# A change to a kernel

A Trainium2 kernel in Tile. Each change is traced through the code before it is run; then its result is given, and at the end why.

## The inputs

From the reference program:

~~~python
D_MODEL = 1024
BATCH = 1
SEQ = 1024
DEPTH = 1
HEAD_DIM = 64
DIL_GROUPS = ((128, 1), (512, 4), (2048, 16))
N_DIL_GROUPS = 3
A_HEADS_PER_GROUP = 4
A_HEADS = N_DIL_GROUPS * A_HEADS_PER_GROUP
A_WIDTH = A_HEADS * HEAD_DIM
A_OUT = A_HEADS_PER_GROUP * HEAD_DIM
SB_HEADS = 8
SB_WIDTH = SB_HEADS * HEAD_DIM
BLOCK = 128
ROPE_THETA = 10000.0
MEM_LEN = 256
X_HEADS = 4
X_HEAD_DIM = 128
X_WIDTH = X_HEADS * X_HEAD_DIM
D_FF = ((8 * D_MODEL // 3 + 127) // 128) * 128
CONV_WIDTH = 3
EPS = 1e-6
IN_COLS = 3 * A_WIDTH + 3 * SB_WIDTH + 2 * D_MODEL
kernel_name = "hybrid_dilated_stickbreak_gated_block"
_drawn_inputs = setup_inputs
def setup_inputs(seed: int = 0) -> dict:
    key = jax.random.key(seed)
    ks = jax.random.split(key, 20)
    f32 = jnp.float32
    def w(k, shape, fan_in):
        return jax.random.normal(k, shape, f32) * (fan_in ** -0.5)
    def gain(k, shape):
        return 1.0 + 0.02 * jax.random.normal(k, shape, f32)
    L = DEPTH
    return {
        "x": jax.random.normal(ks[0], (BATCH, SEQ, D_MODEL), f32),
        "mem": jax.random.normal(ks[1], (BATCH, MEM_LEN, D_MODEL), f32),
        "ln_mix_g": gain(ks[2], (L, D_MODEL)),
        "w_in": w(ks[3], (L, D_MODEL, IN_COLS), D_MODEL),
        "b_gate": 0.02 * jax.random.normal(ks[4], (L, 2 * D_MODEL), f32),
        "w_branch_a": w(ks[5], (L, A_OUT, D_MODEL), A_OUT),
        "w_branch_b": w(ks[6], (L, SB_WIDTH, D_MODEL), SB_WIDTH),
        "w_out": w(ks[7], (L, D_MODEL, D_MODEL), D_MODEL),
        "ln_x_g": gain(ks[8], (L, D_MODEL)),
        "ln_mem_g": gain(ks[9], (L, D_MODEL)),
        "w_xq": w(ks[10], (L, D_MODEL, X_WIDTH), D_MODEL),
        "w_xkv": w(ks[11], (L, D_MODEL, 2 * X_WIDTH), D_MODEL),
        "w_xo": w(ks[12], (L, X_WIDTH, D_MODEL), X_WIDTH),
        "ln_ffn_g": gain(ks[13], (L, D_MODEL)),
        "w_up": w(ks[14], (L, D_MODEL, 2 * D_FF), D_MODEL),
        "conv_w": w(ks[15], (L, CONV_WIDTH, 2 * D_FF), CONV_WIDTH),
        "conv_b": 0.02 * jax.random.normal(ks[16], (L, 2 * D_FF), f32),
        "w_down": w(ks[17], (L, D_FF, D_MODEL), D_FF),
        "ln_f_g": gain(ks[18], (D_MODEL,)),
    }
def setup_inputs(seed=0):
    import zlib
    import numpy as np
    out = dict(_drawn_inputs(seed))
    spreads = {}
    factors = {'ln_mix_g': 5.767,
     'b_gate': 8.0,
     'ln_x_g': 8.0,
     'ln_mem_g': 8.0,
     'ln_ffn_g': 3.783,
     'conv_b': 3.973,
     'ln_f_g': 2.902}
    for name, (base, spread) in spreads.items():
        noise = np.random.default_rng([zlib.crc32(name.encode()), seed]).standard_normal(out[name].shape)
        drawn = base * np.exp(spread * noise) if base else spread * noise
        out[name] = __import__('jax').numpy.asarray(drawn.astype(out[name].dtype))
    for name, factor in factors.items():
        out[name] = (out[name] * factor).astype(out[name].dtype)
    return out
~~~

## The kernel

This version passes the check below. Parts that the changes do not touch are left out, as marked.

~~~python
from contextlib import ExitStack
import concourse.bass as bass
import concourse.tile as tile
from concourse import mybir
from concourse._compat import with_exitstack
F32 = mybir.dt.float32
F32R = mybir.dt.float32r
AF = mybir.ActivationFunctionType
ALU = mybir.AluOpType
PSUM = bass.MemoryType.PSUM
DRAM = bass.MemoryType.DRAM
P = 128
T = 1024
D = 1024
NK = D // P
HT = 512
MEM = 256
EPS = 1e-6
NEG = -1.0e30
DIL = (1, 4, 16)
NA = 6
NS = 4
# ... lines 23 to 47 stand in the diff
        raw = bp.tile([P, n], F32, tag="wr", name="wr", bufs=3)
        nc.sync.dma_start(raw, dram)
        return raw
    def split(raw):
        n = raw.shape[1]
        hi = bp.tile([P, n], F32R, tag="wh", name="wh", bufs=4)
        lo = bp.tile([P, n], F32R, tag="wl", name="wl", bufs=4)
# ... lines 55 to 62 stand in the diff
        hi = bp.tile([P, NK, HT], F32R, tag="a2h", name="a2h", bufs=2)
        lo = bp.tile([P, NK, HT], F32R, tag="a2l", name="a2l", bufs=2)
        return hi, lo
    def mm3(ps, wl, rl, first, last):
        (wh, wo), (rh, ro) = wl, rl
        nc.tensor.matmul(ps, wh, rh, start=first, stop=False)
        nc.tensor.matmul(ps, wh, ro, start=False, stop=False)
        nc.tensor.matmul(ps, wo, rh, start=False, stop=last)
    def hilo(hi, lo, ps, scale=None):
        if scale is None:
            nc.scalar.activation(hi, ps, AF.Copy)
            nc.vector.tensor_tensor(lo, ps, f(hi), op=ALU.subtract)
# ... lines 75 to 87 stand in the diff
            tp = pp.tile([P, 512], F32, tag="tr", name="trg", bufs=2)
            for i, xn in enumerate(xns):
# ... lines 90 to 100 stand in the diff
    cst = ap.tile([P, 512], F32, name="cst")
# ... lines 102 to 149 stand in the diff
            for h in range(2):
                for kk in range(4):
# ... lines 152 to 165 stand in the diff
            if dil == 1:
                nc.scalar.activation(xs[:, h * HT:(h + 1) * HT], ps[h], AF.Copy)
            else:
                nc.scalar.activation(xs.rearrange("p (r l) -> p r l", r=dil)[:, :, h * n:(h + 1) * n],
# ... lines 170 to 201 stand in the diff
        if g not in tab:
            c = ap.tile([P, T], F32, tag="cos", name="cos")
# ... lines 204 to 209 stand in the diff
        for b in range(4):
            o = (b ^ 1) * 32
            nc.gpsimd.dma_start(xw[b * 32:(b + 1) * 32], xs[o:o + 32])
        nc.vector.tensor_tensor(xs, xs, c, op=ALU.mult)
        nc.gpsimd.tensor_tensor(xw, xw, s, op=ALU.mult)
        nc.vector.tensor_tensor(xs, xs, xw, op=ALU.add)
        return xs
    pairs = {}
    def proj_pair(p):
        st = pairs[p] = {}
        dil = DIL[p // 2] if p < NA else 1
        jq, jk, jv = (p, 6 + p, 12 + p) if p < NA else (18 + p - NA, 22 + p - NA, 26 + p - NA)
        def do_q():
            xs = evac_perm(jq, dil)
            if p < NA:
# ... lines 225 to 290 stand in the diff
            t = t4 * 4 + q
            c = ap.tile([P, 3, 2, OW], F32, tag="kg", name="cmb", bufs=4)
            nc.gpsimd.dma_start(c.rearrange("p a b c -> p (a b c)"), o_d[t * P:(t + 1) * P, :])
            m = c[:, :, :, 128:130]
            l = c[:, :, :, 130:132]
            w = ap.tile([P, 8, 2, 2], F32, tag="cw", name="cw", bufs=2)
# ... lines 297 to 300 left out
            for g in range(3):
                nc.vector.tensor_tensor(e[:, g], m[:, g], mx, op=ALU.subtract)
            nc.scalar.activation(e.rearrange("p a b c -> p (a b c)"), e.rearrange("p a b c -> p (a b c)"), AF.Exp,
                                 scale=0.125)
            el = w[:, 4:7]
            for g in range(3):
                nc.vector.tensor_tensor(el[:, g], e[:, g], l[:, g], op=ALU.mult)
# ... lines 308 to 314 stand in the diff
                dst = y if g == 0 else ys
                for b in range(2):
                    nc.vector.tensor_tensor(dst[:, b], c[:, g, b, 0:128].rearrange("p (h d) -> p h d", h=2),
                                            e[:, g, b].unsqueeze(2).to_broadcast([P, 2, 64]), op=ALU.mult)
                if g:
                    nc.vector.tensor_tensor(y, y, ys, op=ALU.add)
            for b in range(2):
                nc.tensor.transpose(tps[b][:, q * P:(q + 1) * P], y[:, b].rearrange("p h d -> p (h d)"), ident)
        for b in range(2):
            ye = ap.tile([P, 512], F32, tag="at", name="ye", bufs=4)
            nc.scalar.activation(ye, tps[b], AF.Copy)
            nc.gpsimd.dma_start(yt_d[b, :, t4 * HT:(t4 + 1) * HT], ye)
    av_cur = {}
    def sb_unit(p, i):
        st = pairs[p]
        L = P * (i + 1)
        if i % 4 == 0:
            av_cur[p] = pp.tile([P, 512], F32, tag="av", name="avs", bufs=1)
        av = av_cur[p]
# ... lines 334 to 353 stand in the diff
            at = []
            for b0 in range(0, i + 1, 4):
                nb = min(4, i + 1 - b0)
                tp = pp.tile([P, 512], F32, tag="tr", name="tra", bufs=2)
                for b in range(nb):
                    nc.tensor.transpose(tp[:, b * P:(b + 1) * P], gg[:, (b0 + b) * P:(b0 + b + 1) * P], ident)
                s = ap.tile([P, 512], F32, tag="at", name="at", bufs=4)
# ... lines 361 to 363 left out
        for b in range(i + 1):
            for a in range(2):
                nc.tensor.matmul(av[a * 64:(a + 1) * 64, (i % 4) * P:(i % 4 + 1) * P],
                                 st["v"][:, b, a * 64:(a + 1) * 64], ats[a][b // 4][:, (b % 4) * P:(b % 4 + 1) * P],
                                 start=b == 0, stop=b == i)
        if i % 4 == 3:
            ye = ap.tile([P, 512], F32, tag="at", name="ye", bufs=4)
            nc.vector.tensor_copy(ye, av)
# ... lines 372 to 382 stand in the diff
            gemms.append((gate, (gates.pop(0),)))
        nu, ngm = len(units), len(gemms)
        if p == NA + NS - 1:
            ngm = TAIL_MIX
        k = 0
        for u, (fn, a) in enumerate(units):
# ... lines 389 to 395 left out
    def quad(name):
        return [pp.tile([P, HT], F32, tag="mm", name=name, bufs=3) for _ in range(3)] + [
            pp.tile([P, HT], F32, tag="av", name=name, bufs=1)]
    def tok_gemm(th, ch, nkg, wdram, lhs, done):
        ps = quad("mmt")
        for kg in range(nkg):
            ws = list(wchunks(wdram[ch, kg]))
            lh = [lhs(2 * kg + kk) for kk in range(2)]
            for t in range(4):
                ts_ = slice(t * P, (t + 1) * P)
                for kk in range(2):
                    lhi, llo = lh[kk]
# ... lines 408 to 430 stand in the diff
    merged = [act2(), act2()]
    for m in range(NK):
        gs = []
# ... lines 434 to 440 stand in the diff
            ws += [(wh[:, c:c + P], wl[:, c:c + P]) for c in range(0, wh.shape[1], P)]
        for th in range(2):
            hs = slice(th * HT, (th + 1) * HT)
            pa = pp.tile([P, HT], F32, tag="mm", name="pa", bufs=3)
            pbr = pp.tile([P, HT], F32, tag="mm", name="pbr", bufs=3)
            for j in range(6):
                yh, yl = yT[j]
# ... lines 448 to 450 left out
            nc.vector.tensor_tensor(gb, pbr, gb, op=ALU.mult)
            nc.vector.tensor_tensor(ga, ga, gb, op=ALU.add)
            hilo(merged[th][0][:, m], merged[th][1][:, m], ga)
    sa.close()
    hpool = ctx.enter_context(tc.tile_pool(name="hpool", bufs=1))
    h = []
    for t in range(8):
# ... lines 458 to 466 stand in the diff
            tok_gemm(th, ch, 4, w_out, lambda k: (hi[:, k], lo[:, k]), residual)
    def feat_gemm(ps, dram, n2):
        for k0, wh, wl in wchunks(dram):
# ... lines 470 to 512 stand in the diff
            for mt in range(2):
                vs = slice(hd * P, (hd + 1) * P)
                mm3(av, (VM[0][:, mt, vs], VM[1][:, mt, vs]), pl[mt], mt == 0, mt == 1)
            o.append(pair_tile("o"))
            hilo(*o[hd], av)
        for hp in range(2):
            for t in range(4):
                soft(hp, t)
            for e in range(2):
                read(hp, e)
        return o
# ... lines 524 to 556 stand in the diff
                    nc.gpsimd.tensor_copy(u[:, 0:2], carry[:, j])
                nc.scalar.activation(u[:, 2:], ps, AF.Copy)
                cw = V_CW + 3 * j
                nc.scalar.activation(y, ps, AF.Identity, scale=vec[:, cw + 2:cw + 3], bias=vec[:, V_CB + j:V_CB + j + 1])
                if th == 0:
                    nc.gpsimd.tensor_copy(carry[:, j], u[:, HT:HT + 2])
                nc.vector.scalar_tensor_tensor(y, u[:, 1:HT + 1], vec[:, cw + 1:cw + 2], y, op0=ALU.mult, op1=ALU.add)
# ... lines 564 to 591 stand in the diff
    inv = (1.0 / (np.float32(10000.0) ** (np.arange(half, dtype=np.float32) * np.float32(2.0 / 64)))).astype(np.float32)
    ang = np.arange(T, dtype=np.float32)[:, None] * inv[None, :]
    cos, sin = np.cos(ang).astype(np.float32), np.sin(ang).astype(np.float32)
    c = np.concatenate([cos, cos, cos, cos], 1).T
    s = np.concatenate([-sin, sin, -sin, sin], 1).T
    tabs = np.stack([np.stack([a.reshape(P, T // d, d).transpose(0, 2, 1).reshape(P, T) for a in (c, s)]) for d in DIL])
# ... lines 598 to 600 left out
    band = np.where((dist >= 0) & (dist <= P), 0.0, NEG)
    k = np.arange(P)[None, :]
    bd = np.where((a >= k) & (a // 64 == k // 64), 0.0, NEG)
    st = np.where(k < a, 0.0, NEG)
    consts = np.concatenate([np.eye(P), band, bd, st], 1).astype(np.float32)
    return np.ascontiguousarray(tabs.astype(np.float32)), np.ascontiguousarray(consts)
def _lay_out(i):
# ... lines 608 to 613 left out
    def tok(w):
        k, n = w.shape
        return c(w.reshape(k // 256, 2, P, n // HT, HT).transpose(3, 0, 2, 1, 4).reshape(n // HT, k // 256, P, 1024))
    def col(v):
        return v.reshape(-1, P).T
    w_in = feat(a["w_in"][0])
    w_br = c(np.concatenate([feat(a["w_branch_a"][0]), feat(a["w_branch_b"][0])], 2))
    cw = a["conv_w"][0].reshape(3, 2 * NF, P).transpose(2, 1, 0).reshape(P, -1)
    vecs = c(np.concatenate([col(a["ln_mix_g"][0]), col(a["ln_x_g"][0]), col(a["ln_mem_g"][0]), col(a["ln_ffn_g"][0]),
                             col(a["b_gate"][0]), col(a["conv_b"][0]), cw], 1))
# ... lines 624 to 630 stand in the diff
    }
def _program(arrays):
    import concourse.bacc as _bacc
    import concourse.tile as _tile
    from concourse import mybir as _mybir
    nc = _bacc.Bacc("TRN2", target_bir_lowering=False, num_devices=1)
    args = [nc.dram_tensor(f"in_{n}_dram", a.shape, _mybir.dt.from_np(a.dtype), kind="ExternalInput").ap()
            for n, a in arrays.items()]
    args.append(nc.dram_tensor("out_0_dram", (T, D), F32, kind="ExternalOutput").ap())
    with _tile.TileContext(nc, schedule_with_timeline_sim=True) as tc:
# ... lines 641 to 648 left out
~~~

## The check

Each version is built for the chip and then run in the instruction-level simulator with its race detector on. The run must end, and the outputs must be finite and agree with the reference within bounds. A version can fail by a data race, a semaphore race, a deadlock, NaN or inf, wrong values, a read of memory that it has not written, or a refusal by the build. The simulator fills memory that was never written with NaN and refuses most reads of bytes that still belong to an earlier tile. Tile gives a tile its slot at its first write; tiles of one tag take their slots in the order in which the code first writes them, while other ready work may be reordered; a deadlock over slots is found when the kernel is built.

## Change 1, to the kernel above

~~~diff
--- before.py
+++ after.py
@@ -23,25 +23,27 @@
 DFF = 2816
 NF = DFF // P
 OW = 132
-GATES = (0, 0, 0, 0, 0, 0, 1, 1, 1)
+NST = 11
+NOST = 5
+CPOS = 8
+GATES = (0, 0, 0, 0, 0, 0, 0, 1, 1)
 TAIL_MIX = 4
 V_MIX, V_X, V_MEM, V_FFN, V_BG, V_CB, V_CW, V_N = 0, 8, 16, 24, 32, 48, 92, 224
 @with_exitstack
-def hybrid_layer(ctx: ExitStack, tc: tile.TileContext, x, mem, w_in, w_br, w_out, w_xq, w_xk, w_xv, w_xo, w_up,
+def hybrid_layer(ctx: ExitStack, tc: tile.TileContext, x, xT, mem, memT, w_in, w_br, w_out, w_xq, w_xk, w_xv, w_xo, w_up,
                  w_down, vecs, ln_f, consts, tabs, out):
     nc = tc.nc
     cp = ctx.enter_context(tc.tile_pool(name="cp", bufs=1))
     dp = ctx.enter_context(tc.tile_pool(name="dp", bufs=1, space=DRAM))
     bp = ctx.enter_context(tc.tile_pool(name="bp", bufs=1))
     pp = ctx.enter_context(tc.tile_pool(name="pp", bufs=1, space=PSUM))
-    skv = ExitStack()
-    kvp = skv.enter_context(tc.tile_pool(name="kvp", bufs=1, side="right"))
     ident = cp.tile([P, P], F32, name="ident")
     vec = cp.tile([P, V_N], F32, name="vec")
-    neghalf = cp.tile([P, 1], F32, name="neghalf")
+    neghalf = cp.tile([P, 8], F32, name="neghalf")
     ga_d = dp.tile([16, P, T], F32, name="ga_d")
     yt_d = dp.tile([6, P, T], F32, name="yt_d")
     o_d = dp.tile([T, NA * OW], F32, name="o_d")
+    rs_d = dp.tile([T], F32, name="rs_d")
     def f(ap):
         return ap.bitcast(F32)
     def raw_w(dram, n=1024):
@@ -55,8 +57,8 @@
         nc.scalar.activation(hi, raw, AF.Copy)
         nc.vector.tensor_tensor(lo, raw, f(hi), op=ALU.subtract)
         return hi, lo
-    def wchunks(dram, n=1024):
-        raw = raw_w(dram, n)
+    def wchunks(dram, n=1024, raw=None):
+        raw = raw_w(dram, n) if raw is None else raw
         for c in range(0, n, 512):
             yield (c // P, ) + split(raw[:, c:min(n, c + 512)])
     def act2():
@@ -75,13 +77,8 @@
         else:
             nc.scalar.activation(hi, ps, AF.Copy, scale=scale)
             nc.vector.scalar_tensor_tensor(lo, ps, scale, f(hi), op0=ALU.mult, op1=ALU.subtract)
-    def rstd_of(xt, junk):
-        ss = bp.tile([P, 1], F32, tag="ss", name="ss", bufs=4)
-        nc.scalar.activation(junk, xt, AF.Square, accum_out=ss)
-        nc.vector.tensor_scalar(ss, ss, 1.0 / D, EPS, op0=ALU.mult, op1=ALU.add)
-        rs = bp.tile([P, 1], F32, tag="rs", name="rs", bufs=4)
-        nc.gpsimd.tensor_tensor(rs, ss, neghalf, op=ALU.pow)
-        return rs
+    def rstd(ss, n=1):
+        nc.gpsimd.tensor_tensor(ss, ss, neghalf[:, :n], op=ALU.pow)
     def transpose_gain(xns, dst, gain):
         n = len(xns)
         for k in range(NK):
@@ -90,11 +87,11 @@
                 nc.tensor.transpose(tp[:, i * P:(i + 1) * P], xn[:, k * P:(k + 1) * P], ident)
             hi, lo = dst(k)
             hilo(hi, lo, tp[:, :n * P], vec[:, gain + k:gain + k + 1])
-    def normed(xt, junk, dst=None):
-        rs = rstd_of(xt, junk)
-        dst = xt if dst is None else dst
-        nc.vector.tensor_scalar(dst, xt, rs, None, op0=ALU.mult)
-        return dst
+    def row_bcast(cols, n):
+        tp = pp.tile([P, 512], F32, tag="tr", name="trr", bufs=2)
+        for i in range(n):
+            nc.tensor.transpose(tp[:, i * P:(i + 1) * P], cols[:, i:i + 1].to_broadcast([P, P]), ident)
+        return tp
     sa = ExitStack()
     ap = sa.enter_context(tc.tile_pool(name="ap", bufs=1, side="right"))
     nc.vector.memset(neghalf, -0.5)
@@ -102,48 +99,42 @@
     band = cst[:, 0:256]
     bdiag = cst[:, 256:384]
     strict = cst[:, 384:512]
-    KT = (kvp.tile([P, 4, MEM], F32R, name="kth"), kvp.tile([P, 4, MEM], F32R, name="ktl"))
-    VM = (kvp.tile([P, 2, HT], F32R, name="vmh"), kvp.tile([P, 2, HT], F32R, name="vml"))
     nT = [act2(), act2()]
-    def junk():
-        return ap.tile([P, D], F32, tag="kg", name="junk", bufs=4)
-    mts = []
-    for t in range(2):
-        mt = ap.tile([P, D], F32, tag="kg", name="mt", bufs=4)
-        nc.sync.dma_start(mt, mem[t * P:(t + 1) * P, :])
-        mts.append(mt)
+    J0 = (0, 6, 12)
+    nc.sync.dma_start(vec, vecs)
+    raw0 = [raw_w(w_in[J0[0]])]
+    ws0 = []
+    for k in range(NK):
+        xt = ap.tile([P, T], F32, tag="xs", name="xt", bufs=4)
+        nc.sync.dma_start(xt, xT[k])
+        if k < 2:
+            raw0.append(raw_w(w_in[J0[k + 1]]))
+        for h in range(2):
+            hilo(nT[h][0][:, k], nT[h][1][:, k], xt[:, h * HT:(h + 1) * HT], vec[:, V_MIX + k:V_MIX + k + 1])
     nc.sync.dma_start(ident, consts[:, 0:P])
-    nc.sync.dma_start(vec, vecs)
-    xts = []
+    nc.sync.dma_start(cst, consts[:, P:])
+    rs8 = ap.tile([P, 8], F32, name="rs8")
     for t in range(8):
-        xt = ap.tile([P, D], F32, tag="st", name="xt", bufs=9)
-        nc.sync.dma_start(xt, x[t * P:(t + 1) * P, :])
-        xts.append(xt)
-    nc.sync.dma_start(cst, consts[:, P:])
-    mT = [ap.tile([P, 4, MEM], F32R, tag="xs", name="mT", bufs=4) for _ in range(4)]
-    transpose_gain([normed(mt, junk()) for mt in mts], lambda k: (mT[k // 4][:, k % 4], mT[2 + k // 4][:, k % 4]), V_MEM)
-    def mem_k():
-        for j in range(4):
-            ps = pp.tile([P, MEM], F32, tag="mm", name="pk", bufs=3)
-            for k0, wh, wl in wchunks(w_xk[j]):
-                for kk in range(4):
-                    k, ks = k0 + kk, slice(kk * P, (kk + 1) * P)
-                    mm3(ps, (wh[:, ks], wl[:, ks]), (mT[k // 4][:, k % 4], mT[2 + k // 4][:, k % 4]), k == 0, k == NK - 1)
-            hilo(KT[0][:, j], KT[1][:, j], ps)
-    def mem_v():
-        ps = [pp.tile([P, HT], F32, tag="mm", name="pv", bufs=3) for _ in range(2)]
-        for kg in range(4):
-            for k0, wh, wl in wchunks(w_xv[kg]):
-                k = 2 * kg + k0 // 4
-                for t in range(2):
-                    ts_ = slice(t * P, (t + 1) * P)
-                    mm3(ps[t], (mT[k // 4][:, k % 4, ts_], mT[2 + k // 4][:, k % 4, ts_]), (wh, wl), k == 0, k == NK - 1)
-        for t in range(2):
-            hilo(VM[0][:, t], VM[1][:, t], ps[t])
-    for th in range(2):
-        xns = [normed(xt, junk()) for xt in xts[4 * th:4 * th + 4]]
-        transpose_gain(xns, lambda k: (nT[th][0][:, k], nT[th][1][:, k]), V_MIX)
-        (mem_v if th else mem_k)()
+        xk = ap.tile([P, D], F32, tag="kg", name="xk", bufs=4)
+        nc.sync.dma_start(xk, x[t * P:(t + 1) * P, :])
+        nc.scalar.activation(xk, xk, AF.Square, accum_out=rs8[:, t:t + 1])
+    nc.vector.tensor_scalar(rs8, rs8, 1.0 / D, EPS, op0=ALU.mult, op1=ALU.add)
+    rstd(rs8, 8)
+    rbc = ap.tile([P, T], F32, name="rbc")
+    for q in range(2):
+        nc.vector.tensor_copy(rbc[:, q * HT:(q + 1) * HT], row_bcast(rs8[:, 4 * q:4 * q + 4], 4))
+    zsc = ap.tile([P, 2, 8], F32, name="zsc")
+    nc.vector.tensor_scalar(zsc[:, 0], rs8, 0.125, None, op0=ALU.mult)
+    nc.vector.tensor_scalar(zsc[:, 1], rs8, -0.125, None, op0=ALU.mult)
+    nc.gpsimd.dma_start(rs_d.rearrange("(t p) -> p t", p=P), rs8)
+    rs_perm = {1: rs8}
+    def load_rs_perm():
+        rs_perm[4] = ap.tile([P, 8], F32, name="rs_p1")
+        rs_perm[16] = ap.tile([P, 8], F32, name="rs_p2")
+        for r in range(4):
+            nc.sync.dma_start(rs_perm[4][:, 2 * r:2 * r + 2], rs_d.rearrange("(c p r) -> r p c", c=2, r=4)[r])
+        for e in range(2):
+            nc.sync.dma_start(rs_perm[16][e * 64:(e + 1) * 64], rs_d.rearrange("(l b e) -> e l b", b=8, e=2)[e])
     def project(j):
         ps = [pp.tile([P, HT], F32, tag="mm", name="mm", bufs=3) for _ in range(2)]
         for k0, wh, wl in wchunks(w_in[j]):
@@ -152,14 +143,32 @@
                     k, ks = k0 + kk, slice(kk * P, (kk + 1) * P)
                     mm3(ps[h], (wh[:, ks], wl[:, ks]), (nT[h][0][:, k], nT[h][1][:, k]), k == 0, k == NK - 1)
         return ps
+    def project_first():
+        bank = lambda tag, bufs: pp.tile([P, HT], F32, tag=tag, name="mm0", bufs=bufs)
+        ps = [[bank("mm", 3), bank("mm", 3)], [bank("mm", 3), bank("av", 1)], [bank("zz", 2), bank("zz", 2)]]
+        for c in range(2):
+            ws = [split(raw0[j][:, c * 512:(c + 1) * 512]) for j in range(3)]
+            for kk in range(4):
+                k, ks = 4 * c + kk, slice(kk * P, (kk + 1) * P)
+                for j in range(3):
+                    for h in range(2):
+                        mm3(ps[j][h], (ws[j][0][:, ks], ws[j][1][:, ks]), (nT[h][0][:, k], nT[h][1][:, k]), k == 0,
+                            k == NK - 1)
+        return dict(zip(J0, ps))
+    ready = project_first()
+    def projected(j):
+        return ready.pop(j) if j in ready else project(j)
+    def evac_rstd(j):
+        ps = projected(j)
+        xs = ap.tile([P, T], F32, tag="xs", name="xr", bufs=4)
+        for h in range(2):
+            hs = slice(h * HT, (h + 1) * HT)
+            nc.vector.tensor_tensor(xs[:, hs], ps[h], rbc[:, hs], op=ALU.mult)
+        return xs
     def gate(j):
-        ps = project(30 + j)
-        g = ap.tile([P, T], F32, tag="xs", name="gpre", bufs=4)
-        for h in range(2):
-            nc.scalar.activation(g[:, h * HT:(h + 1) * HT], ps[h], AF.Identity, bias=vec[:, V_BG + j:V_BG + j + 1])
-        nc.gpsimd.dma_start(ga_d[j], g)
+        nc.gpsimd.dma_start(ga_d[j], evac_rstd(30 + j))
     def evac_perm(j, dil):
-        ps = project(j)
+        ps = projected(j)
         xs = ap.tile([P, T], F32, tag="xs", name="xs", bufs=4)
         n = HT // dil
         for h in range(2):
@@ -170,32 +179,37 @@
                                      ps[h].rearrange("p (l r) -> p r l", r=dil), AF.Copy)
         return xs
     def q_stacks(src):
-        qa = ap.tile([P, T], F32R, tag="st", name="qa", bufs=9)
-        qb = ap.tile([P, T], F32R, tag="st", name="qb", bufs=9)
+        qa = ap.tile([P, T], F32R, tag="st", name="qa", bufs=NST)
+        qb = ap.tile([P, T], F32R, tag="st", name="qb", bufs=NST)
         nc.scalar.activation(qa[0:64], src[0:64], AF.Copy)
         nc.scalar.activation(qb[64:128], src[64:128], AF.Copy)
         nc.vector.tensor_tensor(qa[64:128], src[0:64], f(qa[0:64]), op=ALU.subtract)
         nc.vector.tensor_tensor(qb[0:64], src[64:128], f(qb[64:128]), op=ALU.subtract)
         return qa, qb
     def k_stacks(src):
-        res = []
-        for lo, hi in ((0, 64), (64, 128)):
-            kh = ap.tile([P, T], F32R, tag="st", name="kh", bufs=9)
-            kl = ap.tile([P, T], F32R, tag="st", name="kl", bufs=9)
-            a, b = slice(lo, hi), slice(64 - lo, 128 - lo)
-            nc.scalar.activation(kh[a], src[a], AF.Copy)
-            nc.vector.tensor_tensor(kl[a], src[a], f(kh[a]), op=ALU.subtract)
-            nc.gpsimd.dma_start(kh[b], kh[a])
-            nc.gpsimd.dma_start(kl[b], kl[a])
-            res.append((kh, kl))
-        return res
-    def v_tokens(xs):
+        kl = ap.tile([P, T], F32R, tag="st", name="kl", bufs=NST)
+        kh = []
+        for r in (0, 64):
+            t = ap.tile([P, T], F32R, tag="st", name="kh", bufs=NST)
+            a, b = slice(r, r + 64), slice(64 - r, 128 - r)
+            nc.scalar.activation(t[a], src[a], AF.Copy)
+            nc.vector.tensor_tensor(kl[a], src[a], f(t[a]), op=ALU.subtract)
+            nc.gpsimd.dma_start(t[b], t[a])
+            kh.append((t, kl, a))
+        return kh
+    def qk(z, q, k, i, c0, n):
+        ql = q[:, i * P:(i + 1) * P]
+        kh, kl, rows = k
+        nc.tensor.matmul(z, ql, kh[:, c0:c0 + n], start=True, stop=False)
+        nc.tensor.matmul(z, ql[rows], kl[rows, c0:c0 + n], start=False, stop=True)
+    def v_tokens(xs, rs):
         v = ap.tile([P, 8, P], F32, tag="v", name="v", bufs=2)
         for q in range(2):
             tp = pp.tile([P, 512], F32, tag="tr", name="trv", bufs=2)
             for i in range(4):
                 nc.tensor.transpose(tp[:, i * P:(i + 1) * P], xs[:, (4 * q + i) * P:(4 * q + i + 1) * P], ident)
-            nc.vector.tensor_copy(v[:, 4 * q:4 * q + 4, :].rearrange("p a b -> p (a b)"), tp)
+            nc.vector.tensor_tensor(v[:, 4 * q:4 * q + 4, :], tp.rearrange("p (a b) -> p a b", a=4),
+                                    rs[:, 4 * q:4 * q + 4].unsqueeze(2).to_broadcast([P, 4, P]), op=ALU.mult)
         return v
     tab = {}
     def rope(xs, g):
@@ -204,6 +218,10 @@
             s = ap.tile([P, T], F32, tag="sin", name="sin")
             nc.sync.dma_start(c, tabs[g, 0])
             nc.sync.dma_start(s, tabs[g, 1])
+            rp = rbc.rearrange("p (l r) -> p r l", r=DIL[g])
+            for tb in (c, s):
+                tv = tb.rearrange("p (r l) -> p r l", r=DIL[g])
+                nc.vector.tensor_tensor(tv, tv, rp, op=ALU.mult)
             tab[g] = (c, s)
         c, s = tab[g]
         xw = ap.tile([P, T], F32, tag="xs", name="xw", bufs=4)
@@ -225,66 +243,81 @@
                 rope(xs, p // 2)
             st["q"] = q_stacks(xs)
         def do_k():
-            xs = evac_perm(jk, dil)
             if p < NA:
+                xs = evac_perm(jk, dil)
                 rope(xs, p // 2)
+            else:
+                xs = evac_rstd(jk)
             st["k"] = k_stacks(xs)
         def do_v():
-            st["v"] = v_tokens(evac_perm(jv, dil))
+            st["v"] = v_tokens(evac_perm(jv, dil), rs_perm[dil])
         return [do_q, do_k, do_v]
-    def dil_unit(p, i):
-        g = p // 2
-        st = pairs[p]
-        if g == 2:
-            win, c0, n, mask, blocks = (i // 2) * 256, (i % 2) * P, P, bdiag, [i]
-        else:
-            nb = 8 if g == 0 else 2
-            if i % nb == 0:
-                win, c0, n, mask, blocks = i * P, 0, P, band[:, 128:256], [i]
+    def dil_scores(us):
+        st = pairs[us[0]["p"]]
+        zs = [pp.tile([P, 2, 256], F32, tag="zz", name="zs", bufs=2) for _ in range(2)]
+        for n_, u in enumerate(us):
+            g, i = u["p"] // 2, u["i"]
+            if g == 2:
+                u["win"] = (i // 2) * 256, (i % 2) * P, P, bdiag, [i]
+            elif i % (8 if g == 0 else 2) == 0:
+                u["win"] = i * P, 0, P, band[:, 128:256], [i]
             else:
-                win, c0, n, mask, blocks = (i - 1) * P, 0, 256, band, [i - 1, i]
-        nb = len(blocks)
-        ps = pp.tile([P, 512], F32, tag="zz", name="zs", bufs=2)
-        sp = ap.tile([P, 2, 256], F32, tag="kg", name="sp", bufs=4)
-        ost = ap.tile([P, OW], F32, tag="ost", name="ost", bufs=3)
-        nm = ap.tile([P, 2], F32, tag="nm", name="nm", bufs=3)
-        for a in range(2):
-            q, (kh, kl) = st["q"][a], st["k"][a]
-            z = ps[:, a * 256:(a + 1) * 256]
-            ql = q[:, i * P:(i + 1) * P]
-            nc.tensor.matmul(z, ql, kh[:, win:win + 256], start=True, stop=False)
-            nc.tensor.matmul(z, ql, kl[:, win:win + 256], start=False, stop=True)
-        for a in range(2):
-            nc.vector.tensor_tensor_reduce(sp[:, a, :n], ps[:, a * 256 + c0:a * 256 + c0 + n], mask, 1.0, NEG * 2,
-                                           ALU.add, ALU.max, ost[:, 128 + a:129 + a])
-        nc.vector.tensor_scalar(nm, ost[:, 128:130], -0.125, None, op0=ALU.mult)
-        for a in range(2):
-            nc.scalar.activation(sp[:, a, :n], sp[:, a, :n], AF.Exp, scale=0.125, bias=nm[:, a:a + 1],
-                                 accum_out=ost[:, 130 + a:131 + a])
+                u["win"] = (i - 1) * P, 0, 256, band, [i - 1, i]
+            for a in range(2):
+                qk(zs[a][:, n_], st["q"][a], st["k"][a], i, u["win"][0], 256)
+        for n_, u in enumerate(us):
+            _, c0, n, mask, u["blocks"] = u["win"]
+            sp = u["sp"] = ap.tile([P, 2, 256], F32, tag="kg", name="sp", bufs=4)
+            ost = u["ost"] = ap.tile([P, OW], F32, tag="ost", name="ost", bufs=NOST)
+            nm = ap.tile([P, 2], F32, tag="nm", name="nm", bufs=3)
+            for a in range(2):
+                nc.vector.tensor_tensor_reduce(sp[:, a, :n], zs[a][:, n_, c0:c0 + n], mask, 1.0, NEG * 2,
+                                               ALU.add, ALU.max, ost[:, 128 + a:129 + a])
+            nc.vector.tensor_scalar(nm, ost[:, 128:130], -0.125, None, op0=ALU.mult)
+            for a in range(2):
+                nc.scalar.activation(sp[:, a, :n], sp[:, a, :n], AF.Exp, scale=0.125, bias=nm[:, a:a + 1],
+                                     accum_out=ost[:, 130 + a:131 + a])
+    def dil_turn(u):
+        nb, sp = len(u["blocks"]), u["sp"]
         tp = pp.tile([P, 512], F32, tag="tr", name="trp", bufs=2)
         for a in range(2):
             for b in range(nb):
                 o = (a * nb + b) * P
                 nc.tensor.transpose(tp[:, o:o + P], sp[:, a, b * P:(b + 1) * P], ident)
-        pt = ap.tile([P, 512], F32, tag="at", name="pt", bufs=4)
+        pt = u["pt"] = ap.tile([P, 512], F32, tag="at", name="pt", bufs=4)
         nc.scalar.activation(pt[:, :2 * nb * P], tp[:, :2 * nb * P], AF.Copy)
+    def dil_read(u):
+        nb, pt, v = len(u["blocks"]), u["pt"], pairs[u["p"]]["v"]
         av = pp.tile([P, 512], F32, tag="av", name="avd", bufs=1)
-        for a in range(2):
-            for b in range(nb):
+        for b in range(nb):
+            for a in range(2):
                 o = (a * nb + b) * P
-                nc.tensor.matmul(av[:, a * 64:(a + 1) * 64], pt[:, o:o + P], st["v"][:, blocks[b], a * 64:(a + 1) * 64],
+                nc.tensor.matmul(av[a * 64:(a + 1) * 64, 0:P], v[:, u["blocks"][b], a * 64:(a + 1) * 64], pt[:, o:o + P],
                                  start=b == 0, stop=b == nb - 1)
-        nc.vector.tensor_copy(ost[:, 0:128], av[:, 0:128])
+        ot = u["ot"] = ap.tile([P, P], F32, tag="ot", name="ot", bufs=2)
+        nc.scalar.activation(ot, av[:, 0:P], AF.Copy)
+    def dil_store(u):
+        p, i, ost = u["p"], u["i"], u["ost"]
+        to = pp.tile([P, 512], F32, tag="tr", name="tro", bufs=2)
+        nc.tensor.transpose(to[:, 0:P], u["ot"], ident)
+        nc.vector.tensor_copy(ost[:, 0:128], to[:, 0:P])
         cols = slice(p * OW, (p + 1) * OW)
-        if g == 0:
+        if p < 2:
             nc.gpsimd.dma_start(o_d[i * P:(i + 1) * P, cols], ost)
-        elif g == 1:
+        elif p < 4:
             r, b = i // 2, i % 2
             nc.gpsimd.dma_start(o_d.rearrange("(l r) c -> r l c", r=4)[r, b * P:(b + 1) * P, cols], ost)
         else:
             for e in range(2):
                 nc.gpsimd.dma_start(o_d.rearrange("(l r) c -> r l c", r=16)[2 * i + e, :, cols],
                                     ost[e * 64:(e + 1) * 64])
+    dil = [dict(p=n // 8, i=n % 8) for n in range(8 * NA)]
+    def dil_step(n):
+        if n % 2 == 0 and n < len(dil):
+            dil_scores(dil[n:n + 2])
+        for d, stage in enumerate((dil_turn, dil_read, dil_store)):
+            if 0 <= n - d - 1 < len(dil):
+                stage(dil[n - d - 1])
     def combine(t4):
         tps = [pp.tile([P, 512], F32, tag="tr", name="trc", bufs=2) for _ in range(2)]
         for q in range(4):
@@ -308,7 +341,7 @@
             nc.vector.tensor_tensor(el[:, 0], el[:, 0], el[:, 1], op=ALU.add)
             nc.vector.tensor_tensor(el[:, 0], el[:, 0], el[:, 2], op=ALU.add)
             nc.vector.reciprocal(w[:, 7], el[:, 0])
-            y = ap.tile([P, 2, 2, 64], F32, tag="ost", name="ycmb", bufs=3)
+            y = ap.tile([P, 2, 2, 64], F32, tag="ost", name="ycmb", bufs=NOST)
             ys = ap.tile([P, 2, 2, 64], F32, tag="at", name="yscr", bufs=4)
             for g in range(3):
                 nc.vector.tensor_tensor(e[:, g], e[:, g], w[:, 7], op=ALU.mult)
@@ -334,20 +367,17 @@
         pieces = [(0, L)] if L <= 512 else ([(0, 384), (384, 640)] if L == 640 else [(0, 512), (512, L)])
         ats = []
         for a in range(2):
-            q, (kh, kl) = st["q"][a], st["k"][a]
-            ql = q[:, i * P:(i + 1) * P]
             kp = ap.tile([P, T], F32, tag="kg", name="kp", bufs=4)
             gg = ap.tile([P, T], F32, tag="kg", name="gg", bufs=4)
             for c0, c1 in pieces:
                 z = pp.tile([P, 512], F32, tag="zz", name="zz", bufs=2)
                 n = max(c1 - c0, 256)
-                nc.tensor.matmul(z[:, :n], ql, kh[:, c0:c0 + n], start=True, stop=False)
-                nc.tensor.matmul(z[:, :n], ql, kl[:, c0:c0 + n], start=False, stop=True)
+                qk(z[:, :n], st["q"][a], st["k"][a], i, c0, n)
                 n = c1 - c0
                 if c1 == L:
                     nc.vector.tensor_tensor(z[:, n - P:n], z[:, n - P:n], strict, op=ALU.add)
-                nc.scalar.activation(kp[:, c0:c1], z[:, :n], AF.Sigmoid, scale=-0.125)
-                nc.scalar.activation(gg[:, c0:c1], z[:, :n], AF.Sigmoid, scale=0.125)
+                nc.scalar.activation(kp[:, c0:c1], z[:, :n], AF.Sigmoid, scale=zsc[:, 1, i:i + 1])
+                nc.scalar.activation(gg[:, c0:c1], z[:, :n], AF.Sigmoid, scale=zsc[:, 0, i:i + 1])
             rev = kp[:, L - 1::-1] if L == T else kp[:, 0:L][:, ::-1]
             nc.vector.tensor_tensor_scan(rev, rev, rev, 1.0, op0=ALU.mult, op1=ALU.bypass)
             nc.vector.tensor_tensor(gg[:, 0:L - 1], gg[:, 0:L - 1], kp[:, 1:L], op=ALU.mult)
@@ -372,11 +402,13 @@
             nc.gpsimd.dma_start(yt_d[2 + p - NA, :, (i // 4) * HT:(i // 4 + 1) * HT], ye)
     for fn in proj_pair(0):
         fn()
+    load_rs_perm()
     gates = list(range(16))
     for p in range(NA + NS):
-        units = [(dil_unit if p < NA else sb_unit, (p, i)) for i in range(8)]
+        units = [(dil_step, (8 * p + i,)) if p < NA else (sb_unit, (p, i)) for i in range(8)]
         if p == NA:
-            units = [(combine, (0,)), (combine, (1,))] + units
+            units[CPOS:CPOS] = [(combine, (0,)), (combine, (1,))]
+            units = [(dil_step, (8 * NA + i,)) for i in range(3)] + units
         gemms = [(fn, ()) for fn in proj_pair(p + 1)] if p + 1 < NA + NS else []
         ng = len(gates) if p == NA + NS - 1 else GATES[p]
         for _ in range(ng):
@@ -408,23 +440,37 @@
                     mm3(ps[t], (lhi[:, ts_], llo[:, ts_]), ws[kk][1:], kg == 0 and kk == 0, kg == nkg - 1 and kk == 1)
         for t in range(4):
             done(4 * th + t, ch, ps[t])
+    ssq = {}
     def residual(t, ch, ps):
         hs = h[t][:, ch * HT:(ch + 1) * HT]
         nc.vector.tensor_tensor(hs, ps, hs, op=ALU.add)
-    def norm_T(th, gain, pool):
+        if ch == 0:
+            ssq[t] = bp.tile([P, 2], F32, tag="ss", name="ss", bufs=16)
+        ss = ssq[t]
+        nc.scalar.activation(ps, hs, AF.Square, accum_out=ss[:, ch:ch + 1])
+        nc.vector.tensor_scalar(ss[:, ch:ch + 1], ss[:, ch:ch + 1], 1.0 / D, ss[:, 0:1] if ch else EPS, op0=ALU.mult,
+                                op1=ALU.add)
+        if ch:
+            rstd(ss[:, 1:2])
+    def norm_T(th, gain, scaled):
         hi, lo = act2()
         xns = []
         for t in range(4 * th, 4 * th + 4):
-            xn = pool.tile([P, D], F32, tag="xb", name="xn", bufs=8)
-            xns.append(normed(h[t], xn, xn))
+            rs = ssq[t][:, 1:2]
+            if scaled:
+                xn = xp.tile([P, D], F32, tag="xb", name="xn", bufs=NXB)
+                nc.vector.tensor_scalar(xn, h[t], rs, None, op0=ALU.mult)
+                xns.append(xn)
+            else:
+                xns.append(h[t])
+                nc.vector.tensor_scalar(rs, rs, XS, None, op0=ALU.mult)
         transpose_gain(xns, lambda k: (hi[:, k], lo[:, k]), gain)
         return hi, lo
     yT = []
     for j in range(6):
         raw = raw_w(yt_d[j])
-        tag, nb = ("st", 9) if j < 4 else ("xs", 4)
-        hi = ap.tile([P, T], F32R, tag=tag, name="yh", bufs=nb)
-        lo = ap.tile([P, T], F32R, tag=tag, name="yl", bufs=nb)
+        hi = ap.tile([P, T], F32R, tag="st", name="yh", bufs=NST)
+        lo = ap.tile([P, T], F32R, tag="st" if j else "v", name="yl", bufs=NST if j else 2)
         nc.scalar.activation(hi, raw, AF.Copy)
         nc.vector.tensor_tensor(lo, raw, f(hi), op=ALU.subtract)
         yT.append((hi, lo))
@@ -434,7 +480,7 @@
         for j in (m, 8 + m):
             g = ap.tile([P, T], F32, tag="kg", name="g", bufs=4)
             nc.sync.dma_start(g, ga_d[j])
-            nc.scalar.activation(g, g, AF.Sigmoid)
+            nc.scalar.activation(g, g, AF.Sigmoid, bias=vec[:, V_BG + j:V_BG + j + 1])
             gs.append(g)
         ws = []
         for _, wh, wl in wchunks(w_br[m], 768):
@@ -458,9 +504,57 @@
         ht = hpool.tile([P, D], F32, name=f"h{t}")
         nc.gpsimd.dma_start(ht, x[t * P:(t + 1) * P, :])
         h.append(ht)
-    sx = ExitStack()
-    xp = sx.enter_context(tc.tile_pool(name="xp", bufs=1, side="right"))
+    xp = ctx.enter_context(tc.tile_pool(name="xp", bufs=1, side="right"))
     XS = P ** -0.5
+    NXB = 14
+    NEARLY = 2
+    carry = xp.tile([P, 2 * NF, 2], F32, name="carry")
+    gF = xp.tile([P, D], F32, name="gF")
+    nc.gpsimd.dma_start(gF, bass.AP(tensor=ln_f.tensor, offset=ln_f.offset, ap=[[0, P], [1, D]]))
+    def slot(shape, dt, name):
+        return xp.tile(shape, dt, tag="xb", name=name, bufs=NXB)
+    KV = {}
+    def mem_prep():
+        KT = KV["k"] = (slot([P, 4, MEM], F32R, "kth"), slot([P, 4, MEM], F32R, "ktl"))
+        VM = KV["v"] = (slot([P, 2, HT], F32R, "vmh"), slot([P, 2, HT], F32R, "vml"))
+        mh = [slot([P, 4, MEM], F32R, "mh") for _ in range(2)]
+        ml = [slot([P, 4, MEM], F32R, "ml") for _ in range(2)]
+        for c in range(2):
+            mr = slot([P, 4, MEM], F32, "mr")
+            nc.gpsimd.dma_start(mr, memT[c])
+            for kk in range(4):
+                g = V_MEM + 4 * c + kk
+                hilo(mh[c][:, kk], ml[c][:, kk], mr[:, kk], vec[:, g:g + 1])
+        rsm = xp.tile([P, 2], F32, name="rsm")
+        for t in range(2):
+            mt = slot([P, D], F32, "mt")
+            nc.gpsimd.dma_start(mt, mem[t * P:(t + 1) * P, :])
+            nc.scalar.activation(mt, mt, AF.Square, accum_out=rsm[:, t:t + 1])
+        nc.vector.tensor_scalar(rsm, rsm, 1.0 / D, EPS, op0=ALU.mult, op1=ALU.add)
+        rstd(rsm, 2)
+        rbm = slot([P, MEM], F32, "rbm")
+        nc.vector.tensor_copy(rbm, row_bcast(rsm, 2)[:, :MEM])
+        KV["m"] = mh, ml, rsm, rbm
+    def mem_kv():
+        KT, VM, (mh, ml, rsm, rbm) = KV["k"], KV["v"], KV["m"]
+        for j in range(4):
+            ps = pp.tile([P, MEM], F32, tag="mm", name="pk", bufs=3)
+            for k0, wh, wl in wchunks(w_xk[j]):
+                for kk in range(4):
+                    k, ks = k0 + kk, slice(kk * P, (kk + 1) * P)
+                    mm3(ps, (wh[:, ks], wl[:, ks]), (mh[k // 4][:, k % 4], ml[k // 4][:, k % 4]), k == 0, k == NK - 1)
+            kf = slot([P, MEM], F32, "kf")
+            nc.vector.tensor_tensor(kf, ps, rbm, op=ALU.mult)
+            hilo(KT[0][:, j], KT[1][:, j], kf)
+        ps = [pp.tile([P, HT], F32, tag="mm", name="pv", bufs=3) for _ in range(2)]
+        for kg in range(4):
+            for k0, wh, wl in wchunks(w_xv[kg]):
+                k = 2 * kg + k0 // 4
+                for t in range(2):
+                    ts_ = slice(t * P, (t + 1) * P)
+                    mm3(ps[t], (mh[k // 4][:, k % 4, ts_], ml[k // 4][:, k % 4, ts_]), (wh, wl), k == 0, k == NK - 1)
+        for t in range(2):
+            hilo(VM[0][:, t], VM[1][:, t], ps[t], rsm[:, t:t + 1])
     def w_out_half(th):
         hi, lo = merged[th]
         for ch in range(2):
@@ -470,43 +564,46 @@
             for kk in range(4):
                 k, ks = k0 + kk, slice(kk * P, (kk + 1) * P)
                 mm3(ps, (wh[:, ks], wl[:, ks]), (n2[0][:, k], n2[1][:, k]), k == 0, k == NK - 1)
-    def pair_tile(name, tag="xb", bufs=8):
-        t = xp.tile([P, 2, HT], F32R, tag=tag, name=name, bufs=bufs)
+    def pair_tile(name):
+        t = slot([P, 2, HT], F32R, name)
         return t[:, 0], t[:, 1]
     def xq_half(n2):
         q = []
         for j in range(4):
             ps = pp.tile([P, HT], F32, tag="mm", name="pq", bufs=3)
             feat_gemm(ps, w_xq[j], n2)
-            q.append(pair_tile("q", "q", 6))
+            q.append(pair_tile("q"))
             hilo(*q[j], ps)
         return q
-    def x_att(q):
+    def x_att(th, q):
         o, pts = [], {}
+        KT, VM = KV["k"], KV["v"]
         def soft(hp, t):
             ts_ = slice(t * P, (t + 1) * P)
             z = pp.tile([P, 2, MEM], F32, tag="zz", name="zx", bufs=2)
             for e in range(2):
                 hd = 2 * hp + e
                 mm3(z[:, e], (q[hd][0][:, ts_], q[hd][1][:, ts_]), (KT[0][:, hd], KT[1][:, hd]), True, True)
+            sc = ssq[4 * th + t][:, 1:2]
             sm = xp.tile([P, 3, 2], F32, tag="sm", name="sm", bufs=4)
             nc.vector.reduce_max(sm[:, 0], z, axis=mybir.AxisListType.X)
-            nc.vector.tensor_scalar(sm[:, 0], sm[:, 0], -XS, None, op0=ALU.mult)
-            pr = xp.tile([P, 2, MEM], F32, tag="pr", name="pr", bufs=4)
+            nc.vector.tensor_scalar(sm[:, 0], sm[:, 0], sc, -1.0, op0=ALU.mult, op1=ALU.mult)
+            if t % 2 == 0:
+                pts[hp, t // 2] = slot([P, 2, 2, MEM], F32, "pr")
+            pr = pts[hp, t // 2][:, t % 2]
             for e in range(2):
-                nc.scalar.activation(pr[:, e], z[:, e], AF.Exp, scale=XS, bias=sm[:, 0, e:e + 1],
+                nc.scalar.activation(pr[:, e], z[:, e], AF.Exp, scale=sc, bias=sm[:, 0, e:e + 1],
                                      accum_out=sm[:, 1, e:e + 1])
             nc.vector.reciprocal(sm[:, 2], sm[:, 1])
             for e in range(2):
                 nc.vector.tensor_scalar(pr[:, e], pr[:, e], sm[:, 2, e:e + 1], None, op0=ALU.mult)
-            pts[hp, t] = pr
         def read(hp, e):
             hd = 2 * hp + e
             pl = []
             for mt in range(2):
                 tp = pp.tile([P, 512], F32, tag="tr", name="trx", bufs=2)
                 for t in range(4):
-                    nc.tensor.transpose(tp[:, t * P:(t + 1) * P], pts[hp, t][:, e, mt * P:(mt + 1) * P], ident)
+                    nc.tensor.transpose(tp[:, t * P:(t + 1) * P], pts[hp, t // 2][:, t % 2, e, mt * P:(mt + 1) * P], ident)
                 pl.append(pair_tile("pt"))
                 hilo(*pl[mt], tp)
             av = pp.tile([P, HT], F32, tag="zz", name="avx", bufs=2)
@@ -524,33 +621,19 @@
     def xo_half(th, o):
         for ch in range(2):
             tok_gemm(th, ch, 2, w_xo, lambda k: o[k], residual)
-    w_out_half(0)
-    n2 = [norm_T(0, V_X, xp)]
-    w_out_half(1)
-    n2.append(norm_T(1, V_X, xp))
-    q0 = xq_half(n2[0])
-    o0 = x_att(q0)
-    q1 = xq_half(n2[1])
-    o1 = x_att(q1)
-    xo_half(0, o0)
-    n3 = [norm_T(0, V_FFN, xp)]
-    xo_half(1, o1)
-    n3.append(norm_T(1, V_FFN, xp))
-    sx.close()
-    skv.close()
-    mp = ctx.enter_context(tc.tile_pool(name="mp", bufs=1, side="right"))
-    carry = mp.tile([P, 2 * NF, 2], F32, name="carry")
-    gF = mp.tile([P, D], F32, name="gF")
-    nc.gpsimd.dma_start(gF, bass.AP(tensor=ln_f.tensor, offset=ln_f.offset, ap=[[0, P], [1, D]]))
-    def up_half(th):
-        acts = []
-        for fi in range(NF):
+    def up_pair(th, fp, acts):
+        if fp < NEARLY:
+            a2 = xp.tile([P, 2, HT], F32, tag="act", name="act", bufs=NEARLY)
+        else:
+            a2 = slot([P, 2, HT], F32, "act")
+        for e in range(2):
+            fi = 2 * fp + e
             ys = []
             for j in (fi, NF + fi):
                 ps = pp.tile([P, HT], F32, tag="mm", name="pu", bufs=3)
                 feat_gemm(ps, w_up[j], n3[th])
-                u = mp.tile([P, HT + 2], F32, tag="u", name="u", bufs=2)
-                y = mp.tile([P, HT], F32, tag="y", name="y", bufs=4)
+                u = xp.tile([P, HT + 2], F32, tag="u", name="u", bufs=2)
+                y = xp.tile([P, HT], F32, tag="y", name="y", bufs=4)
                 if th == 0:
                     nc.gpsimd.memset(u[:, 0:2], 0.0)
                 else:
@@ -564,28 +647,50 @@
                 nc.vector.scalar_tensor_tensor(y, u[:, 0:HT], vec[:, cw:cw + 1], y, op0=ALU.mult, op1=ALU.add)
                 ys.append(y)
             nc.scalar.activation(ys[0], ys[0], AF.Silu)
-            a = mp.tile([P, HT], F32, tag="act", name="act", bufs=NF)
-            nc.vector.tensor_tensor(a, ys[0], ys[1], op=ALU.mult)
-            acts.append(a)
-        return acts
-    def final(t, ch, ps):
-        residual(t, ch, ps)
-        if ch == 0:
-            return
-        junk = mp.tile([P, D], F32, tag="fo", name="fo", bufs=2)
-        rs = rstd_of(h[t], junk)
-        nc.vector.scalar_tensor_tensor(junk, h[t], rs, gF, op0=ALU.mult, op1=ALU.mult)
-        nc.sync.dma_start(out[t * P:(t + 1) * P, :], junk)
+            nc.vector.tensor_tensor(a2[:, e], ys[0], ys[1], op=ALU.mult)
+            acts.append(a2[:, e])
     def down_half(th, acts):
+        fo = bp.tile([P, 4, D], F32, tag="a2h", name="fo", bufs=2)
         def lhs(k):
-            hi = mp.tile([P, HT], F32R, tag="ah", name="ah", bufs=3)
-            lo = mp.tile([P, HT], F32R, tag="al", name="al", bufs=3)
-            hilo(hi, lo, acts[k])
-            return hi, lo
+            hl = pair_tile("ahl")
+            hilo(*hl, acts[k])
+            return hl
+        def final(t, ch, ps):
+            residual(t, ch, ps)
+            hs = slice(ch * HT, (ch + 1) * HT)
+            ft = fo[:, t % 4]
+            nc.vector.tensor_tensor(ft[:, hs], h[t][:, hs], gF[:, hs], op=ALU.mult)
+            if ch:
+                rs = ssq[t][:, 1:2]
+                nc.vector.tensor_scalar(ft[:, 0:HT], ft[:, 0:HT], rs, None, op0=ALU.mult)
+                nc.scalar.activation(ft[:, HT:], ft[:, HT:], AF.Copy, scale=rs)
+                nc.sync.dma_start(out[t * P:(t + 1) * P, :], ft)
         for ch in range(2):
             tok_gemm(th, ch, NF // 2, w_down, lhs, final)
-    for th in range(2):
-        down_half(th, up_half(th))
+    NP_ = NF // 2
+    mem_prep()
+    w_out_half(0)
+    n2 = [norm_T(0, V_X, False)]
+    mem_kv()
+    q0 = xq_half(n2[0])
+    o0 = x_att(0, q0)
+    w_out_half(1)
+    n2.append(norm_T(1, V_X, False))
+    xo_half(0, o0)
+    n3 = [norm_T(0, V_FFN, True)]
+    q1 = xq_half(n2[1])
+    o1 = x_att(1, q1)
+    acts = [[], []]
+    for fp in range(NEARLY + 1):
+        up_pair(0, fp, acts[0])
+    xo_half(1, o1)
+    n3.append(norm_T(1, V_FFN, True))
+    for fp in range(NEARLY + 1, NP_):
+        up_pair(0, fp, acts[0])
+    down_half(0, acts[0])
+    for fp in range(NP_):
+        up_pair(1, fp, acts[1])
+    down_half(1, acts[1])
 def _tables():
     import numpy as np
     half = 32
@@ -624,7 +729,8 @@
     tabs, consts = _tables()
     xkv = a["w_xkv"][0]
     return {
-        "x": c(a["x"][0]), "mem": c(a["mem"][0]), "w_in": w_in, "w_br": w_br, "w_out": tok(a["w_out"][0]),
+        "x": c(a["x"][0]), "xT": c(a["x"][0].T.reshape(NK, P, T)), "mem": c(a["mem"][0]),
+        "memT": c(a["mem"][0].reshape(MEM, 2, 4, P).transpose(1, 3, 2, 0)), "w_in": w_in, "w_br": w_br, "w_out": tok(a["w_out"][0]),
         "w_xq": feat(a["w_xq"][0]), "w_xk": feat(xkv[:, :512]), "w_xv": tok(xkv[:, 512:])[0],
         "w_xo": tok(a["w_xo"][0]), "w_up": feat(a["w_up"][0]), "w_down": tok(a["w_down"][0]),
         "vecs": vecs, "ln_f": c(a["ln_f_g"]), "consts": consts, "tabs": tabs,
~~~

### Trace

1. Hunks in order.
 - Constants: `NST = 11`, `NOST = 5`, `CPOS = 8`, new `GATES`. Arguments `xT` and `memT`; `kvp` goes; `neghalf` becomes [P,8]; DRAM tile `rs_d`.
 - `rstd` and `row_bcast` replace `rstd_of` and `normed`.
 - Start: `nT` comes from `xT` without the norm; `rs8`, `rbc`, `zsc`, `rs_perm` are new; memory work moves later.
 - `project_first` takes 6 PSUM banks; `evac_rstd` serves gates and stick-breaking keys.
 - `k_stacks` shares one `kl`; `qk` uses 64 rows for the second product; `v_tokens` scales by `rs`; the rope tables are scaled by `rbc`.
 - Dilated units become the pipeline `dil_scores`, `dil_turn`, `dil_read`, `dil_store`.
 - `sb_unit` scales by `zsc`; `combine` moves; `yT` uses tags `st` and `v`.
 - `residual` gathers squares into `ssq`; `norm_T` may leave rows unscaled; the gate bias moves into the sigmoid.
 - One pool `xp` with tag `xb` of 14 slots; `mem_prep`, `mem_kv`, `up_pair`, `down_half` and a new order.

2. Host layouts. The dict order x, xT, mem, memT matches the signature. `xT[k]` is [P,T]. `memT` reshapes (256,2,4,128) and transposes (1,3,2,0) to [2,P,4,256]; gain column `V_MEM + 4 * c + kk` is the same feature block.

3. First projection. Banks: mm 3, av 1, zz 2, plus tr 2 elsewhere: 8 in all. `raw0` holds the three `wr` slots. `wh` has 4 slots: chunk 0 takes 3, chunk 1 takes the fourth and then waits for chunk 0's matmuls, which need nothing of chunk 1. The `ready` banks are emptied by do_q, do_k and do_v before `dil_scores` needs zz or `dil_read` needs av. No cycle.

4. Is the deferred norm in every consumer? `rs8` columns 0..7 are each written by one Square, then pow. `row_bcast` transposes a column repeated over 128 columns, so every partition holds the 128 token values; it writes every column of `rbc`. The Trainium skill does not say that a zero step is barred in a TensorE operand. Dilated q and k pass through tables multiplied by permuted `rbc`; the rotated copy keeps its token, so the factor is right. Stick-breaking k uses `evac_rstd`, and q's factor is `zsc[:, 0/1, i:i+1]`, partition = query token of block i. v is scaled per token. Gates use `evac_rstd` and get their bias at the later sigmoid. All covered.

5. `rs_perm`. Dilation 4: block 2r+c, partition p is token (c*128+p)*4+r; the source `"(c p r) -> r p c"` gives c*512+4p+r. Dilation 16: block b, partition e*64+l is token 16l+2b+e; `"(l b e) -> e l b"` agrees. All 8 columns of both tiles are written, and `load_rs_perm()` runs before pair 2's do_v. The read from `rs_d` follows its gpsimd store through a tracked DRAM tile.

6. `qk`. Head 0: q rows 0-63 are high, 64-127 low; kh holds the high part twice; then `ql[rows]` with `kl[rows]` adds high times low. Head 1 mirrors it with rows 64-127. Both halves of `kl` are written, one per loop pass. Row tiles: could rows 0-63 and rows 64-127 meet in one bank? "TensorE: PSUM" pages, on the PSUM Partial Sum Buffer, have the Trainium skill warn that different row tiles in one bank collide. Here `zs[a]` is one full bank (2*256*4 = 2048 bytes) per head, and sb's `z` is one bank per head and piece. The only mix in a bank is a full 128-row product with one 64-row product, which share array rows. No two disjoint row tiles share a bank.

7. Bits in `zs[a]`. Unit 1's start clears the bits of unit 0's half, but unit 0's pair of matmuls has finished accumulating. Data stay.

8. `dil_read`: b is outer, a inner, so with two blocks both groups are open in bank av. Outputs are partitions 0-63 and 64-127. The Trainium skill's PSUM page makes the cleared zone bank times written quadrants, so quadrants 0-1 and 2-3 stay independent. The product is v.T @ pt, [64,128]; `dil_store` transposes to tokens by dims. Right shape and meaning.

9. Pipeline slots. Step n (even) writes scores n and n+1, then turn n-1, read n-2, store n-3. ost live: n-3..n+1 = 5 = `NOST`; n-4 was stored in step n-1. sp live: n-1, n, n+1 = 3 of 4. pt at most 2 of 4, ot at most 2 of 2: ot n-2 is written while n-3 is pending, and n-4 is gone. First trip n=0: only scores. Last: `dil_step` 48, 49, 50 turn 47, read 47, store 47 before any sb unit takes av. Both combines come after, at the end of pair 6, so `o_d` is complete.

10. v and st slots. v of pair p is last read at step 8(p+1)+1, while do_v of p+2 is the third gemm of that pair; the spreading lines are left out. The old v's readers precede any later need for it in every ordinary spread. st: 5 tiles per pair, two pairs = 10 of 11. The final `yT`: 6 hi + 5 lo = 11 in st, one lo in v, where pair 8's slot is free. Both tags are 4096 bytes per slot.

11. xb slots. mem_prep: mh, ml 4, mr 2, mt 2, rbm = 9; kth to vml get slots only in `mem_kv`: 4+1+4+kf = 10. x_att: KV 4 + q 4 + pr 2 + pt 2 + o 1 at most near 14, and q 0/1 is free after the first softs; in the second pair KV 4 + o 2 + q 2 + pr 2 + pt 2 + o 2 = 14 as an upper count. Does pair tile order block? Every releaser stands earlier in the code than the write that waits. Up: acts 2..10 = 9, during `norm_T` o1 or xn add 4; down adds ahl tiles with 5 spare. up_pair(1) reuses them after `down_half(0)`.

12. Tag a2h: nT, merged, n2, n3, then fo. n2[1] needs merged[1], consumed by `w_out_half(1)` before; n3[0] needs n2[0], consumed by `xq_half`; n3[1] follows xq_half(n2[1]); fo (4*1024*4 = 16384 bytes, same size) takes n3[0]'s slot after all `up_pair(0, ..)`. No cycle.

13. SBUF bytes. bp: 12288+8192+8192+32768+32768+512 = 94720; cp 1440: 96160. With ap: cst 2048, st 45056, xs 16384, kg 16384, ost 5120, at 8192, v 8192, cos/sin 8192, rbc 4096, ot 1024, small 512 = 115200; total 211360. The old sum with kvp's 16384 was 211968, so any unseen tag fits as it did. Later: 96160 + hpool 32768 + xp (57344+352+4096+8192+4160+8192+160 = 82496) = 211424, against about 208 KiB. It fits by about 1,400.

14. `residual`. ch 0: ss0/D + EPS; ch 1: ss1/D plus column 0, then pow on column 1. Square's throwaway output goes to `ps` as fp32 after the DVE read it; ScalarE may write PSUM in 4-byte dtype. `norm_T(.., False)` multiplies column 1 by XS, and `x_att` reads `ssq` before `xo_half` replaces it: true for th 0 and th 1. The exponent scale and negated maximum both use `sc`, positive, so no overflow. `n3` uses the fresh xo value.

15. Cross attention: KT columns are scaled by `rbm` (256 columns written, 256 read); VM rows by `rsm[:, t]`. pr tile [P,2,2,MEM] is indexed t//2, t%2 in both places.

16. `final`: `ft` half 0 is written at ch 0, scaled at ch 1 along with half 1, then stored. `acts[k]`, k = 2*fp+e, matches lhs(2*kg+kk) up to 21. `gF` and `carry` exist first; th 0 writes carry before th 1 reads it, since all `up_pair(0, ..)` precede.

17. Names: the top-level `h` loop variable is replaced by `h = []` before `residual` runs; `dil` is shadowed only by parameters and locals. `row_bcast` reads `ident` after its DMA.

18. Weighing. No fault was found. The riskiest new accesses are the two heads' 64-row products, closed by `zs = [pp.tile([P, 2, 256], ...) for _ in range(2)]`, one bank per head, and the 14-slot tag, closed by the counts of step 11. What remains open is builder acceptance of the zero-step transpose operand and of the 1-D DRAM tile. The forecast is a pass.

Verdict before the run: it passes the check (chance of passing: 77 in 100).

### Result

The version passed the check.

## Why change 1 passed

A near version failed with a data race:

~~~text
PsumBankConflict: PSUM bank conflict (core 0): PE WRITE(zs_501) and the earlier PE WRITE(zs_501) both use PSUM bank 6, partitions 0-31, and nothing orders them: the earlier instruction is PE instruction #219 and engine PE is only synchronized with PE instructions through #206. PSUM collision: two Tensor Engine matmuls from different row tiles (stationary operands at SBUF partitions 0 and 64, tiling mode 64x128) write the same PSUM bank quadrant (partitions 0-127 and 0-127) without ordering. The PE array runs different row tiles of one tiling mode concurrently; on trn2 this is NRT error 1004 (PSUM_COLLISION) at 4 or more fp32 columns per matmul and silently wrong sums at 1-2 columns.
[cut]
~~~

From that version to this one (the hunks that bear on the fault; 2 others are left out):

~~~diff
--- before.py
+++ after.py
@@ -252,27 +253,29 @@
             st["v"] = v_tokens(evac_perm(jv, dil), rs_perm[dil])
         return [do_q, do_k, do_v]
-    def dil_scores(u):
-        p, i = u["p"], u["i"]
-        g, st = p // 2, pairs[p]
-        if g == 2:
-            win, c0, n, mask, blocks = (i // 2) * 256, (i % 2) * P, P, bdiag, [i]
-        elif i % (8 if g == 0 else 2) == 0:
-            win, c0, n, mask, blocks = i * P, 0, P, band[:, 128:256], [i]
-        else:
-            win, c0, n, mask, blocks = (i - 1) * P, 0, 256, band, [i - 1, i]
-        ps = pp.tile([P, 512], F32, tag="zz", name="zs", bufs=2)
-        sp = ap.tile([P, 2, 256], F32, tag="kg", name="sp", bufs=4)
-        ost = ap.tile([P, OW], F32, tag="ost", name="ost", bufs=NOST)
-        nm = ap.tile([P, 2], F32, tag="nm", name="nm", bufs=3)
-        for a in range(2):
-            qk(ps[:, a * 256:(a + 1) * 256], st["q"][a], st["k"][a], i, win, 256)
-        for a in range(2):
-            nc.vector.tensor_tensor_reduce(sp[:, a, :n], ps[:, a * 256 + c0:a * 256 + c0 + n], mask, 1.0, NEG * 2,
-                                           ALU.add, ALU.max, ost[:, 128 + a:129 + a])
-        nc.vector.tensor_scalar(nm, ost[:, 128:130], -0.125, None, op0=ALU.mult)
-        for a in range(2):
-            nc.scalar.activation(sp[:, a, :n], sp[:, a, :n], AF.Exp, scale=0.125, bias=nm[:, a:a + 1],
-                                 accum_out=ost[:, 130 + a:131 + a])
-        u.update(blocks=blocks, sp=sp, ost=ost)
+    def dil_scores(us):
+        st = pairs[us[0]["p"]]
+        zs = [pp.tile([P, 2, 256], F32, tag="zz", name="zs", bufs=2) for _ in range(2)]
+        for n_, u in enumerate(us):
+            g, i = u["p"] // 2, u["i"]
+            if g == 2:
+                u["win"] = (i // 2) * 256, (i % 2) * P, P, bdiag, [i]
+            elif i % (8 if g == 0 else 2) == 0:
+                u["win"] = i * P, 0, P, band[:, 128:256], [i]
+            else:
+                u["win"] = (i - 1) * P, 0, 256, band, [i - 1, i]
+            for a in range(2):
+                qk(zs[a][:, n_], st["q"][a], st["k"][a], i, u["win"][0], 256)
+        for n_, u in enumerate(us):
+            _, c0, n, mask, u["blocks"] = u["win"]
+            sp = u["sp"] = ap.tile([P, 2, 256], F32, tag="kg", name="sp", bufs=4)
+            ost = u["ost"] = ap.tile([P, OW], F32, tag="ost", name="ost", bufs=NOST)
+            nm = ap.tile([P, 2], F32, tag="nm", name="nm", bufs=3)
+            for a in range(2):
+                nc.vector.tensor_tensor_reduce(sp[:, a, :n], zs[a][:, n_, c0:c0 + n], mask, 1.0, NEG * 2,
+                                               ALU.add, ALU.max, ost[:, 128 + a:129 + a])
+            nc.vector.tensor_scalar(nm, ost[:, 128:130], -0.125, None, op0=ALU.mult)
+            for a in range(2):
+                nc.scalar.activation(sp[:, a, :n], sp[:, a, :n], AF.Exp, scale=0.125, bias=nm[:, a:a + 1],
+                                     accum_out=ost[:, 130 + a:131 + a])
     def dil_turn(u):
         nb, sp = len(u["blocks"]), u["sp"]
@@ -311,7 +314,9 @@
     dil = [dict(p=n // 8, i=n % 8) for n in range(8 * NA)]
     def dil_step(n):
-        for d, stage in enumerate((dil_scores, dil_turn, dil_read, dil_store)):
-            if 0 <= n - d < len(dil):
-                stage(dil[n - d])
+        if n % 2 == 0 and n < len(dil):
+            dil_scores(dil[n:n + 2])
+        for d, stage in enumerate((dil_turn, dil_read, dil_store)):
+            if 0 <= n - d - 1 < len(dil):
+                stage(dil[n - d - 1])
     def combine(t4):
         tps = [pp.tile([P, 512], F32, tag="tr", name="trc", bufs=2) for _ in range(2)]
~~~

The riskiest place is `qk`. Its second product uses `ql[rows]` and `kl[rows, ...]`, which makes it a 64-row tile: rows 0-63 for head 0, rows 64-127 for head 1. The skill's PSUM page says different row tiles must not write one bank × quadrant at once, and the message applies that rule.

The near version gave both heads one bank: `qk(ps[:, a * 256:(a + 1) * 256], ...)`. Its two 64-row products therefore wrote the same partitions of a single bank. The report names `zs_501`, bank 6 and stationary operands at partitions 0 and 64. The earlier write is PE instruction #219, and PE is synchronized with its own instructions only through #206. Disjoint columns do not help, and neither did head 1's full product standing between the two.

The passing version allocates two `zs` banks and writes `zs[a][:, n_]`. The halves of a bank now separate two units of one head, so every 64-row product in a bank uses the same row tile. Calling `dil_scores(dil[n:n + 2])` on even steps fills both halves. A later pair's tile takes a bank only after VectorE has read it. In `sb_unit` each piece has its own `z`, read by both sigmoids before reuse.

The kernel before the change multiplied all 128 rows in both products, so it had no 64-row tile here.

On a chip. No chip run of this version is shown, and a pass in the simulator leaves that open.

The trace in hindsight. The forecast was right. Step 6 decided it: it asked the row-tile question and closed it with one bank per head.

One false phrase, step 6: "with one 64-row product". A dilated `zs[a]` bank receives two, one per unit, both on the same rows, so its finding stands. The step also omits how reuse of a `zz` bank by the other head in `sb_unit` is ordered; the sigmoid reads do that.

The byte totals of step 13 (211360, 211968, 211424) recount correctly, as do the five live `ost` tiles of step 9.

Step 10 rests on left-out spreading lines, and the end of step 11's count is loose. The result settles both for this build, along with step 18's doubts over the zero-step transpose operand and the 1-D DRAM tile.

To carry over. When a change cuts a matmul's contraction to a 64-row slice, list for each PSUM bank the start rows of every such product; in one tiling mode, rows 0 and rows 64 may not write one bank × quadrant unordered, even in disjoint columns.
